# A change to a kernel

A Trainium2 kernel in Tile. Each change is traced through the code before it is run; then its result is given, and at the end why.

## The inputs

From the reference program:

~~~python
D_MODEL = 1024
BATCH = 1
SEQ = 256
DEPTH = 2
D_CONV = D_MODEL
CONV_GROUPS = 8
SHORT_CONV_K = 3
D_RNN = D_MODEL
RNN_HEADS = 4
RNN_HEAD_DIM = D_RNN // RNN_HEADS
RNN_CONV_K = 4
LRU_C = 8.0
N_BRANCH = 2
D_FF = 2816
D_IN = 3 * D_CONV + 2 * D_RNN + N_BRANCH * D_MODEL
SPLITS = (D_CONV, 2 * D_CONV, 3 * D_CONV, 3 * D_CONV + D_RNN, 3 * D_CONV + 2 * D_RNN)
ALPHA = (2.0 * DEPTH) ** 0.25
BETA = (8.0 * DEPTH) ** -0.25
LN_EPS = 1e-5
DEPTH_2 = 1
CHUNK = 64
QBLK = 128
EPS = 1e-6
REC_HEADS = 4
REC_DK = 128
REC_DV = 128
REC_W = REC_HEADS * REC_DV
ATT_HEADS = 8
ATT_DH = 64
ATT_W = ATT_HEADS * ATT_DH
IDX_HEADS = 8
IDX_DIM = 64
TOPK_MAX = 256
NUM_BUCKETS = 32
MAX_DISTANCE = 128
N_GROUPS = 4
EXPERTS_PER_GROUP = 4
N_EXPERTS = N_GROUPS * EXPERTS_PER_GROUP
TOP_K_EXPERTS = 2
D_EXPERT = 512
MIX_W = REC_W + ATT_W
D_IN_2 = int(sum(IN_SIZES))
IN_OFFSETS = tuple(int(o) for o in np.cumsum(IN_SIZES)[:-1])
_drawn_inputs = setup_inputs
def setup_inputs(seed=0):
    out = dict(first_inputs(seed))
    for name, value in second_inputs(seed + 1).items():
        if name != "x":
            out[name + "_2"] = value
    return out
def setup_inputs(seed=0):
    import zlib
    import numpy as np
    out = dict(_drawn_inputs(seed))
    spreads = {}
    factors = {'b_merge': 2.964,
     'rg_b': 6.037,
     'norm1_g_2': 3.137,
     'norm2_g_2': 8.0,
     'lb_logits_2': 8.0,
     'rec_out_g_2': 8.0,
     'q_norm_g_2': 8.0,
     'k_norm_g_2': 8.0,
     'idx_k_norm_g_2': 3.952,
     'idx_k_norm_b_2': 4.735,
     'attn_out_g_2': 8.0,
     'b_rg_2': 8.0,
     'b_re_2': 42.444}
    for name, (base, spread) in spreads.items():
        noise = np.random.default_rng([zlib.crc32(name.encode()), seed]).standard_normal(out[name].shape)
        drawn = base * np.exp(spread * noise) if base else spread * noise
        out[name] = __import__('jax').numpy.asarray(drawn.astype(out[name].dtype))
    for name, factor in factors.items():
        out[name] = (out[name] * factor).astype(out[name].dtype)
    return out
~~~

## The kernel

This version passes the check below. Parts that the changes do not touch are left out, as marked.

~~~python
import math
from collections import deque
from contextlib import ExitStack
import concourse.bass as bass
import concourse.tile as tile
from concourse import mybir
from concourse._compat import with_exitstack
F32 = mybir.dt.float32
F32R = mybir.dt.float32r
I32 = mybir.dt.int32
U8 = mybir.dt.uint8
AF = mybir.ActivationFunctionType
# ... lines 13 to 15 left out
D = 1024
S = 256
# ... lines 18 to 24 left out
NSPLIT = 6
NSTAG = 5
OFF_B, OFF_C, OFF_V, OFF_XR, OFF_YR, OFF_G = 0, 1024, 2048, 3072, 4096, 5120
Z_RQ, Z_RF, Z_RI, Z_RG, Z_AQ, Z_AK, Z_AV, Z_IQ, Z_IK = 0, 512, 1024, 1536, 2048, 2560, 3072, 3584, 4096
V_BM, V_SC, V_RC, V_RCB, V_RGB, V_AP, V_LAYER = 0, 16, 40, 72, 80, 96, 104
V_BADA = 2 * V_LAYER
V_N1 = V_BADA + 48
V_N2 = V_N1 + 8
# ... lines 33 to 39 stand in the diff
R_QG, R_KG, R_IG, R_IB, R_AO, R_RO, R_BR, NROW = 0, 64, 128, 192, 256, 768, 1280, 1300
C_IOTA, C_LT, C_MASK, C_SCAN, C_W4, NCONST = 128, 256, 384, 1408, 1664, 1668
LEVELS = (1, 2, 4, 8, 16, 32, 64)
def weight_order():
    order = []
    ada = iter(range(48))
    def fill(n):
        order.extend(("ada", next(ada)) for _ in range(n))
    def ffn(l, j):
        for p in range(NPAIR):
            order.extend([("w1", l, j, p, 0), ("w1", l, j, p, 1)])
            if 1 <= p <= NPAIR - NSTAG - 1:
                order.append(("w2", l, j, p - 1))
        for k in range(NPAIR - NSTAG - 1, NPAIR):
            order.append(("w2", l, j, k))
    def mixer(l):
        for g in range(2):
            b = 4 * g
            for i in (0, 2):
                order.extend([("in", l, OFF_YR, b + i), ("in", l, OFF_YR, b + i + 1),
# ... lines 60 to 69 stand in the diff
                order.append(("wo", l, i - 1))
        for k in range(8 - NSTAG, 8):
            order.append(("wo", l, k))
    f = iter(FILL)
    for l in range(DEPTH):
        ffn(l, 0)
        fill(next(f))
        mixer(l)
        fill(next(f))
        ffn(l, 1)
        fill(next(f))
    order.append(("zik",))
    for o in (Z_IQ, Z_RF, Z_RQ):
        order.extend(("zw", o, i) for i in range(4))
    for o in (Z_AQ, Z_AK, Z_AV, Z_RI, Z_RG):
        order.extend(("zt", o, q) for q in range(4))
    fill(next(f))
    order.extend(("wout", k) for k in range(8))
    fill(next(f))
    if len(order) % 2:
        order.append(("pad",))
    order.extend(moe_order())
    return order
def moe_order():
    def first(e):
        return [("m1", e, q) for q in range(4)] + [("m3", e, q) for q in range(4)]
    order = first(0)
    for e in range(16):
        if e < 15:
            order.extend(first(e + 1))
        order.extend(("m2", e, q) for q in range(4))
    return order
class Weights:
    def __init__(self, tc, blocks, order, raw_pool, split_pool):
        self.nc = tc.nc
        self.gp = 0
        self.blocks, self.order = blocks, order
        self.raw_pool, self.split_pool = raw_pool, split_pool
        self.nb = (len(order) + 1) // 2
        self.raw, self.split = {}, {}
# ... lines 110 to 113 left out
            t = self.raw_pool.tile([128, 2048], F32, tag="raw", name="raw")
# ... lines 115 to 123 left out
    def pump(self, n=1):
        while n > 0 and self.nsplit < len(self.order):
            h = self.nsplit
            kind = self.order[h][0]
# ... lines 128 to 136 left out
            self.nc.scalar.copy(t[:, 0], r)
            eng = self.nc.gpsimd if self.gp and h % self.gp == 0 else self.nc.vector
# ... lines 139 to 144 left out
    def take(self, *key):
        if self.order[self.ntake][0] == "pad":
            self.ntake += 1
        h = self.ntake
        assert self.order[h] == key, (self.order[h], key)
# ... lines 150 to 162 left out
def kernel_body(ctx, tc, x, blocks, vecs, lnrows, consts, rows, bias_w, wr, out, stop=None):
    nc = tc.nc
    order = weight_order()
    ctx.enter_context(tc.manual_schedule())
    cpool = ctx.enter_context(tc.tile_pool(name="cpool", bufs=1))
    raw_pool = ctx.enter_context(tc.tile_pool(name="rawp", bufs=NRAW))
    split_pool = ctx.enter_context(tc.tile_pool(name="splitp", bufs=NSPLIT))
    apool = ctx.enter_context(tc.tile_pool(name="apool", bufs=1))
    W = Weights(tc, blocks, order, raw_pool, split_pool)
    bg, bg2 = deque(), deque()
    def step(budget):
        for q in (bg, bg2):
            left = budget
            while q and left > 0:
                try:
                    left -= next(q[0])
                except StopIteration:
                    q.popleft()
    def flush():
        while bg or bg2:
            step(0.01)
    def done(n=1, pump=None, work=1.3):
        W.release(n)
        W.pump(n if pump is None else pump)
        step(work)
    xres = apool.tile([128, 2, 1024], F32, name="xres")
    ident = cpool.tile([128, 128], F32, name="ident")
    vec = cpool.tile([128, NV], F32, name="vec")
    modc = cpool.tile([128, 48], F32, name="modc")
# ... lines 192 to 196 left out
    nc.sync.dma_start(xres[:, 0], x[0, 0:128, :])
    nc.scalar.dma_start(ident, consts[:, 0:128])
    W.load()
    nc.scalar.dma_start(xres[:, 1], x[0, 128:256, :])
# ... lines 201 to 205 left out
    p1 = s1.enter_context(tc.tile_pool(name="p1", bufs=1))
# ... lines 207 to 219 left out
    def split_out(dst_hi, dst_lo, src):
        nc.scalar.copy(dst_hi, src)
        nc.vector.tensor_sub(dst_lo, src, dst_hi.bitcast(F32))
    def ws(ps, half, xT, nk=8, cols=128):
        w = half[:, :, 0:nk * cols].rearrange("p h (k c) -> p h k c", k=nk)
        for k in range(nk):
            nc.tensor.matmul(ps, w[:, 0, k], xT[:, 0, k], start=(k == 0), stop=False)
            nc.tensor.matmul(ps, w[:, 0, k], xT[:, 1, k], start=False, stop=False)
            nc.tensor.matmul(ps, w[:, 1, k], xT[:, 0, k], start=False, stop=(k == nk - 1))
# ... lines 229 to 234 left out
    fills = iter(FILL)
    ada_next = [0]
    pending = []
    scratch = [lambda name: p1.tile([128, 512], F32, tag="t512", bufs=3, name=name)]
    def fill(n):
        fill_end()
        while n > 0:
            m = min(n, 4)
            c0 = ada_next[0]
            ps = mm_tile()
            for i in range(m):
                w = W.take("ada", c0 + i).rearrange("p (k c) -> p k c", k=8)
                for k in range(8):
                    nc.tensor.matmul(ps[0:1, i * 128:i * 128 + 128], sil_c[:, k:k + 1], w[:, k], start=(k == 0), stop=(k == 7))
                W.release_raw()
            r = scratch[0]("adar")
            nc.scalar.copy(r[0:1, 0:128 * m], ps[0:1, 0:128 * m])
            pending.append((c0, m, r))
            ada_next[0] = c0 + m
            n -= m
            if n:
                fill_end()
    def fill_end():
        while pending:
            c0, m, r = pending.pop()
            ps = mm_tile()
            for i in range(m):
                nc.tensor.matmul(ps[:, i:i + 1], r[0:1, i * 128:i * 128 + 128], one1, start=True, stop=True)
            nc.vector.tensor_add(modc[:, c0:c0 + m], ps[:, 0:m], vec[:, V_BADA + c0:V_BADA + c0 + m])
# ... lines 264 to 276 stand in the diff
                                       ap=[[0, 128], [1, 2048]]).rearrange("p (a d) -> p a d", a=2))
        return g
    def ln_vec(T, acc, g):
        s = p1.tile([128, 1024], F32, tag="grp4", bufs=1, name="lns")
        st = p1.tile([128, 2, 6], F32, tag="lnst", bufs=2, name="lnst")
        mv = p1.tile([128, 4], F32, tag="lnmv", bufs=2, name="lnmv")
        for n in range(2):
            sl = slice(n * 512, n * 512 + 512)
            nc.vector.scalar_tensor_tensor(s[:, sl], xres[:, T, sl], ALPHA, acc[T][n], op0=ALU.mult, op1=ALU.add)
            nc.vector.bn_stats(st[:, n], s[:, sl])
# ... lines 287 to 289 left out
        for n in range(2):
            sl = slice(n * 512, n * 512 + 512)
            nc.vector.scalar_tensor_tensor(s[:, sl], s[:, sl], mv[:, 0:1], g[:, 0, sl], op0=ALU.subtract, op1=ALU.mult)
            nc.vector.scalar_tensor_tensor(xres[:, T, sl], s[:, sl], mv[:, 3:4], g[:, 1, sl], op0=ALU.mult, op1=ALU.add)
    def new_acc():
        return [[acc_pool.tile([128, 512], F32, tag="acc", name="acc") for _ in range(2)] for _ in range(2)]
    def tail(keys, acts, acc, vec_fn, tr_fn, first=False):
        halves = [W.take(*k) for k in keys]
        n = len(halves)
        preload(AF.Sqrt)
        for i, h in enumerate(halves):
            ts(acc, 0, h, acts[i], first and i == 0, i == n - 1)
        vec_fn(0)
        W.gp = 1
# ... lines 304 to 315 stand in the diff
        nc.scalar.activation(dst, ssum, AF.Sqrt, bias=eps[:, 1:2], scale=scale)
        nc.vector.reciprocal(dst, dst)
    def rms_in(acc, g, xT):
        xn = {}
        a1 = cpool.tile([128, 8], F32, name="a1")
        def vec_fn(T):
            ln_vec(T, acc, g)
            t = p1.tile([128, 1024], F32, tag=("gely", "xc")[T], name="xn")
            ss = p1.tile([128, 2], F32, tag="lnmv2", bufs=2, name="ss")
            nc.scalar.activation(t, xres[:, T], AF.Square, accum_out=ss[:, 0:1])
            root(ss[:, 1:2], ss[:, 0:1], 1.0 / D)
            nc.vector.tensor_scalar(t, xres[:, T], ss[:, 1:2], None, op0=ALU.mult)
            xn[T] = t
# ... lines 329 to 346 stand in the diff
        hs = {}
        def pair(p):
            ps = mm_tile()
            for u in range(2):
                h = W.take("w1", l, j, p, u)
                ws(ps[:, u * 256:u * 256 + 256], h, xT)
                W.release()
                if u == 0:
                    W.pump(1)
            sl = p1.tile([128, 512], F32, tag="t512", bufs=3, name="sl")
            nc.scalar.activation(sl[:, 0:256], ps[:, 0:256], AF.Silu)
            h32 = p1.tile([128, 256], F32, tag="t256", bufs=4, name="h32")
            nc.vector.scalar_tensor_tensor(h32, ps[:, 256:512], 0.5, sl[:, 0:256], op0=ALU.mult, op1=ALU.mult)
            W.pump(1)
            ht = p1.tile([128, 2, 256], F32R, tag="h2k", bufs=8, name="ht")
            split_out(ht[:, 0], ht[:, 1], h32)
            hs[p] = ht
            step(1.2)
        for p in range(NPAIR):
            pair(p)
            if 1 <= p <= NPAIR - NSTAG - 1:
                h = W.take("w2", l, j, p - 1)
# ... lines 369 to 372 left out
        h = W.take("w2", l, j, k)
        for T in range(2):
# ... lines 375 to 378 left out
        ks = range(NPAIR - NSTAG, NPAIR)
        if last:
            vf, tf = rms_in(acc, g, xn)
        else:
            vf, tf = (lambda T: ln_vec(T, acc, g)), (lambda T: to_xT(xn, xres[:, T], T))
        tail([("w2", l, j, k) for k in ks], [hs[k] for k in ks], acc, vf, tf)
        return xn
    def mixer(l, xT, g):
# ... lines 387 to 392 stand in the diff
            b = 4 * grp
            gely = p1.tile([128, 4, 256], F32, tag="gely", name="gely")
            xc = p1.tile([128, 4, 256], F32, tag="xc", name="xc")
            gi = p1.tile([128, 4, 256], F32, tag="gi", name="gi")
            gr = p1.tile([128, 4, 256], F32, tag="gr", name="gr")
            aa = p1.tile([128, 4, 256], F32, tag="grp4", name="aa")
            xch = {}
            for i in (0, 2):
                ps = mm_tile()
                for q in range(2):
                    h = W.take("in", l, OFF_YR, b + i + q)
                    ws(ps[:, q * 256:q * 256 + 256], h, xT)
# ... lines 405 to 407 left out
                for q in range(2):
                    h = W.take("in", l, OFF_XR, b + i + q)
                    ws(ps[:, q * 256:q * 256 + 256], h, xT)
                    done(1)
                for q in range(2):
                    f = b + i + q
                    xp = p1.tile([128, 260], F32, tag="xp", bufs=2, name="xp")
                    nc.vector.memset(xp[:, 0:3], 0.0)
                    nc.scalar.copy(xp[:, 3:259], ps[:, q * 256:q * 256 + 256])
                    o = xc[:, i + q]
                    nc.vector.tensor_scalar(o, xp[:, 0:256], col(V_RC + f), col(V_RCB + f), op0=ALU.mult, op1=ALU.add)
                    for t in range(1, 4):
                        nc.vector.scalar_tensor_tensor(o, xp[:, t:t + 256], col(V_RC + 8 * t + f), o, op0=ALU.mult, op1=ALU.add)
                    xh = p1.tile([128, 2, 256], F32R, tag="h2k", bufs=8, name="xch")
                    split_out(xh[:, 0], xh[:, 1], o)
                    xch[i + q] = xh
            def gates(hd):
                half = W.take("rg", l, 2 * grp + hd)
                w = half.rearrange("p h (g k c) -> p h g k c", g=2, k=2)
                for gt in range(2):
                    ps = mm_tile()
                    for q in range(2):
                        o = ps[:, q * 256:q * 256 + 256]
                        for k in range(2):
                            xk = xch[2 * hd + k]
                            wk = w[:, :, gt, k, q * 128:q * 128 + 128]
                            nc.tensor.matmul(o, wk[:, 0], xk[:, 0], start=(k == 0), stop=False)
                            nc.tensor.matmul(o, wk[:, 0], xk[:, 1], start=False, stop=False)
                            nc.tensor.matmul(o, wk[:, 1], xk[:, 0], start=False, stop=(k == 1))
                    dst = (gi, gr)[gt]
                    for q in range(2):
                        f = 2 * hd + q
                        nc.scalar.activation(dst[:, f], ps[:, q * 256:q * 256 + 256], AF.Sigmoid,
                                             bias=col(V_RGB + 8 * gt + b + f), scale=1.0)
                done(1)
            def lru(grp=grp, b=b, gely=gely, xc=xc, gi=gi, gr=gr, aa=aa):
                for f in range(4):
                    nc.scalar.activation(aa[:, f], gr[:, f], AF.Exp, scale=lruc[:, l, 0, b + f:b + f + 1])
                yield 0.5
                for f in range(4):
                    nc.scalar.activation(gr[:, f], gr[:, f], AF.Tanh, scale=lruc[:, l, 1, b + f:b + f + 1])
                yield 0.5
                for f in (0, 2):
                    a2 = p1.tile([128, 512], F32, tag="t512", bufs=3, name="a2")
                    av = aa[:, f:f + 2].rearrange("p a t -> p (a t)")
                    gv = gr[:, f:f + 2].rearrange("p a t -> p (a t)")
                    nc.scalar.activation(a2, av, AF.Square)
                    nc.vector.scalar_tensor_tensor(gv, a2, 1.0, gv, op0=ALU.add, op1=ALU.mult)
                    yield 0.6
                g_ = gr.rearrange("p a t -> p (a t)")
                nc.scalar.activation(g_, g_, AF.Sqrt)
                nc.vector.memset(gr[:, :, 0:1], 1.0)
                yield 1.0
                nc.vector.tensor_mul(gi, gi, xc)
                yield 1.1
                nc.vector.tensor_mul(gi, gi, gr)
                yield 1.1
                for f in range(4):
                    nc.vector.tensor_tensor_scan(xc[:, f], aa[:, f], gi[:, f], 0.0, op0=ALU.mult, op1=ALU.add)
                    yield 0.33
                nc.vector.tensor_mul(xc, xc, gely)
                yield 1.1
                split_out(hg[:, 0, b:b + 4], hg[:, 1, b:b + 4], xc)
                yield 1.1
            for i in (0, 2):
                pcs = []
                for q in range(2):
                    f = b + i + q
                    ps = mm_tile()
                    h = W.take("in", l, OFF_C, f)
                    ws(ps[:, 0:256], h, xT)
                    done(1)
                    h = W.take("in", l, OFF_V, f)
                    ws(ps[:, 256:512], h, xT)
                    done(1)
                    cs = p1.tile([128, 256], F32, tag="t256", bufs=4, name="cs")
                    nc.scalar.copy(cs, ps[:, 0:256])
                    pc = p1.tile([128, 260], F32, tag="xp", bufs=2, name="pc")
                    nc.vector.memset(pc[:, 0:2], 0.0)
                    nc.vector.tensor_mul(pc[:, 2:258], ps[:, 256:512], cs)
                    cv = p1.tile([128, 256], F32, tag="t256", bufs=4, name="cv")
                    nc.vector.tensor_scalar(cv, pc[:, 0:256], col(V_SC + f), None, op0=ALU.mult)
# ... lines 490 to 499 stand in the diff
                    ws(ps[:, q * 256:q * 256 + 256], h, xT)
                    done(1)
                for q in range(2):
# ... lines 503 to 508 stand in the diff
            ps = mm_tile()
            for q in range(2):
                h = W.take("in", l, OFF_G, 8 * q + i)
                ws(ps[:, q * 256:q * 256 + 256], h, xT)
                done(1)
            gs = p1.tile([128, 512], F32, tag="t512", bufs=3, name="gs")
            for q in range(2):
# ... lines 516 to 518 left out
            h = W.take("woc", l, i)
# ... lines 520 to 523 left out
            h = W.take("wor", l, i)
            ws(ps[:, 256:512], h, hg)
            done(1)
            m2 = p1.tile([128, 512], F32, tag="t512", bufs=3, name="m2")
            nc.vector.tensor_mul(m2, ps, gs)
            m1 = p1.tile([128, 256], F32, tag="t256", bufs=4, name="m1")
            nc.vector.tensor_add(m1, m2[:, 0:256], m2[:, 256:512])
            mt = p1.tile([128, 2, 256], F32R, tag="h2k", bufs=8, name="mt")
            split_out(mt[:, 0], mt[:, 1], m1)
            ms[i] = mt
            if 1 <= i <= 8 - NSTAG:
                h = W.take("wo", l, i - 1)
# ... lines 536 to 540 left out
        tail([("wo", l, k) for k in ks], [ms[k] for k in ks], acc,
             lambda T: ln_vec(T, acc, g), lambda T: to_xT(xn, xres[:, T], T))
        return xn
    def setup():
# ... lines 545 to 552 left out
        nc.vector.tensor_scalar(zv[2], zv[1], 2.0, None, op0=ALU.add)
# ... lines 554 to 557 left out
        nc.vector.tensor_scalar(zv[3], zv[2], 1.0 / (2 * n + 1), 1.0 / (2 * n - 1), op0=ALU.mult, op1=ALU.add)
        yield 0.6
        for k in range(n - 2, -1, -1):
            nc.vector.tensor_mul(zv[3], zv[3], zv[2])
            nc.vector.tensor_scalar(zv[3], zv[3], 1.0 / (2 * k + 1), None, op0=ALU.add)
# ... lines 563 to 565 left out
        nc.vector.scalar_tensor_tensor(zv[3], zv[3], 2.0, zv[0], op0=ALU.mult, op1=ALU.add)
# ... lines 567 to 571 left out
    def bias_rows():
        bw = p1.tile([128, 512], F32, tag="t512", bufs=3, name="bw")
        ext_s = p1.tile([128, 512], F32, tag="t512", bufs=3, name="ext_s")
        relb = p1.tile([32, 8], F32, name="relb")
        nc.gpsimd.dma_start(bw[0:32], bias_w[:, 0:512])
        nc.gpsimd.dma_start(relb, bias_w[:, 512:520])
        yield BIG
        ps = mm_tile()
        nc.tensor.matmul(ps[0:8, :], relb, bw[0:32], start=True, stop=True)
        nc.scalar.copy(ext_s[0:8], ps[0:8, :])
        nc.gpsimd.dma_start(bass.AP(tensor=scr.tensor, offset=scr.offset, ap=[[512, 8], [4096, 128], [1, 512]]),
# ... lines 583 to 591 stand in the diff
    n = 0
    for l in range(DEPTH):
        for part in range(3):
            g = load_ln(3 * l + part)
            if part == 1:
                xT = mixer(l, xT, g)
            else:
                xT = ffn(l, part // 2, xT, g, l == 1 and part == 2)
            n += 1
            if stop == n:
                for T in range(2):
                    nc.sync.dma_start(out[0, T * 128:T * 128 + 128, :], xres[:, T])
                s1.close()
                return
    s1.close()
    s2 = ExitStack()
    p2 = s2.enter_context(tc.tile_pool(name="p2", bufs=1, reuse_waits="tile"))
    def t4(shape, dt=F32, name="t4"):
# ... lines 610 to 620 stand in the diff
    lbc = p2.tile([128, 6, 4], F32, name="lbc")
    qs = p2.tile([128, 4, 256], F32, name="qs")
    ks = p2.tile([128, 4, 256], F32, name="ks")
    bs = p2.tile([128, 4, 256], F32, name="bs")
    kd = [p2.tile([128, 4, 256], F32, name=f"kd{i}") for i in range(2)]
    qd = [p2.tile([128, 4, 256], F32, name=f"qd{i}") for i in range(2)]
    atT = p2.tile([128, 2, 4, 128], F32, name="atT")
    a01 = p2.tile([128, 4, 128], F32, name="a01")
    vv = p2.tile([128, 2, 512], F32, name="vv")
    gate = p2.tile([128, 2, 512], F32, name="gate")
    av = p2.tile([128, 2, 512], F32, name="av")
    qT = p2.tile([128, 4, 256], F32, name="qT")
    kT = p2.tile([128, 4, 256], F32, name="kT")
    idx = p2.tile([128, 384], F32, name="idx")
    ikT = p2.tile([128, 256], F32, name="ikT")
    iw = p2.tile([128, 2, 8], F32, name="iw")
    gqk = p2.tile([128, 64], F32, name="gqk")
    def row_tile(o):
        r = t2("rowt")
        nc.gpsimd.dma_start(r, bass.AP(tensor=rows.tensor, offset=rows.offset + o, ap=[[0, 128], [1, 512]]))
        return r
    def prepare():
# ... lines 643 to 656 left out
        nc.vector.tensor_scalar(lbc[:, 5], lbc[:, 4], -1.0, 1.0, op0=ALU.mult, op1=ALU.add)
# ... lines 658 to 661 left out
    def index_keys(ikw):
        pt = mm_tile()
        transposes(pt, ikw, 2)
        ikd = t2("ikd")
        st = p2.tile([128, 2, 6], F32, name="ist")
        mv = p2.tile([128, 2, 4], F32, name="imv")
        for T in range(2):
# ... lines 669 to 674 left out
        for T in range(2):
# ... lines 676 to 678 left out
            nc.vector.scalar_tensor_tensor(
                ikd[:, T * 128:T * 128 + 128].rearrange("p (r d) -> p r d", r=2), a[:, None, :].to_broadcast([128, 2, 64]),
                mv[:, T, 3:4], row[:, None, R_IB:R_IB + 64].to_broadcast([128, 2, 64]), op0=ALU.mult, op1=ALU.add)
        yield BIG
        pt = mm_tile()
        transposes(pt, ikd, 2)
        nc.scalar.copy(ikT, pt[:, 0:256])
        yield 0.1
    def index_scores(iq):
        for T, nk, o, per in ((1, 256, 128, 2), (0, 128, 0, 4)):
            dst = idx[:, o:o + nk]
            for c in range(8 // per):
# ... lines 691 to 696 left out
                r = t2("relu")
                nc.scalar.activation(r, ps, AF.Relu, scale=0.125)
                for i, h in enumerate(heads):
# ... lines 700 to 703 left out
                    else:
                        nc.vector.scalar_tensor_tensor(dst, ri, w, dst, op0=ALU.mult, op1=ALU.add)
# ... lines 706 to 708 left out
        mx = p2.tile([128, 2, 8], F32, name="mx")
        for _ in range(8):
            for T, o, nk in ((0, 0, 128), (1, 128, 256)):
                nc.vector.max(mx[:, T], idx[:, o:o + nk])
                nc.vector.match_replace(idx[:, o:o + nk], mx[:, T], idx[:, o:o + nk], -3.0e38)
            yield 1.2
        nc.vector.tensor_scalar(idx, idx, -2.9e38, NEG, op0=ALU.is_gt, op1=ALU.mult)
        yield 0.3
    def decay(f):
        for h in range(4):
            nc.vector.tensor_scalar(f[:, h], f[:, h], lbc[:, 5, h:h + 1], lbc[:, 4, h:h + 1], op0=ALU.mult, op1=ALU.add)
        nc.vector.tensor_scalar(ks, f, -1.0, 1.0, op0=ALU.mult, op1=ALU.add)
        yield 1.4
# ... lines 722 to 728 stand in the diff
    def merge_level(n, lhs, rhs):
        for T in range(2):
            ps = mm_tile()
            sl = slice(T * 128, T * 128 + 128)
            for h in range(4):
                nc.tensor.matmul(ps[:, h * 128:h * 128 + 128], lhs[:, h, sl], rhs[:, h, sl], start=True, stop=True)
            nc.vector.copy_predicated(atT[:, T], mask[:, n:n + 1, :].to_broadcast([128, 4, 128]),
                                      ps.rearrange("p (h t) -> p h t", h=4))
    def across():
        K, Q = kd[1], qd[1]
        bc = bs.rearrange("p h (c t) -> p h c t", c=4)
        Kc, Qc = K.rearrange("p h (c t) -> p h c t", c=4), Q.rearrange("p h (c t) -> p h c t", c=4)
        nc.gpsimd.tensor_tensor(Kc[:, :, 0:2], bc[:, :, 0:2, 63:64].to_broadcast([128, 4, 2, 64]), bc[:, :, 0:2], op=ALU.subtract)
        nc.gpsimd.tensor_tensor(Kc[:, :, 0], Kc[:, :, 0], bc[:, :, 1, 63:64].to_broadcast([128, 4, 64]), op=ALU.add)
        nc.gpsimd.tensor_copy(Qc[:, :, 2], bc[:, :, 2])
        nc.gpsimd.tensor_tensor(Qc[:, :, 3], bc[:, :, 3], bc[:, :, 2, 63:64].to_broadcast([128, 4, 64]), op=ALU.add)
# ... lines 745 to 749 left out
    def level_in(n):
# ... lines 751 to 755 left out
        bl, br = halves(bs)
# ... lines 757 to 768 left out
    def levels():
# ... lines 770 to 781 left out
        ps = mm_tile()
        for h in range(4):
            nc.tensor.matmul(ps[:, h * 128:h * 128 + 128], kd[1][:, h, 0:128], qd[1][:, h, 128:256], start=True, stop=True)
        nc.scalar.copy(a01.rearrange("p h t -> p (h t)"), ps)
        yield 0.1
    def head_rms(src, ss, H):
        sq = t2("sq")
        nc.scalar.activation(sq, src, AF.Square)
        nc.vector.tensor_reduce(ss, sq.rearrange("p (h d) -> p h d", h=H), axis=AX.X, op=ALU.add)
# ... lines 791 to 793 left out
    def recurrence(mixT):
        rs = []
        for T in range(2):
            ps = mm_tile()
            for h in range(4):
                o = ps[:, h * 128:h * 128 + 128]
                sl = slice(h * 128, h * 128 + 128)
                nc.tensor.matmul(o, atT[:, T, h], vv[:, T, sl], start=True, stop=(T == 0))
                if T:
                    nc.tensor.matmul(o, a01[:, h], vv[:, 0, sl], start=False, stop=True)
            ss = p2.tile([128, 4], F32, tag="ss4", bufs=2, name="ss4")
            head_rms(ps, ss, 4)
            r = t2("rec")
            nc.vector.tensor_tensor(by_head(r, 4), by_head(ps, 4), ss[:, :, None].to_broadcast([128, 4, 128]), op=ALU.mult)
            nc.vector.tensor_mul(r, r, gate[:, T])
            rs.append(r)
            yield BIG
        for T in range(2):
            pt = mm_tile()
            transposes(pt, rs[T], 4)
            sl = slice(T * 128, T * 128 + 128)
            split_out(mixT[:, 0, 0:4, sl], mixT[:, 1, 0:4, sl], by_head(pt, 4))
            yield 0.6
    def qk_norm(src, dst, g):
        for T in range(2):
            ss = p2.tile([128, 8], F32, tag="ss8", bufs=2, name="ss8")
# ... lines 820 to 826 left out
        for T in range(2):
            pt = mm_tile()
            transposes(pt, src[:, T], 4)
            nc.scalar.copy(dst[:, :, T * 128:T * 128 + 128], by_head(pt, 4))
            yield 0.1
    def attention(mixT, oa):
        sums = p2.tile([128, 16], F32, name="sums")
        mxs = p2.tile([128, 16], F32, name="mxs")
        bts, lgs = {}, {}
        braw = []
        for i in range(2):
# ... lines 838 to 840 left out
            braw.append(b)
        def bias(h):
            b = braw[h // 4][:, h % 4]
            bm = p2.tile([128, 384], F32, tag="bm", bufs=2, name="bm")
# ... lines 845 to 847 left out
        def logits(h):
# ... lines 849 to 853 left out
            lg = p2.tile([128, 384], F32, tag="lg", bufs=2, name="lg")
# ... lines 855 to 861 left out
        def values(h):
            pt = mm_tile()
            transposes(pt, lgs.pop(h), 3)
            pT = p2.tile([128, 384], F32, tag="pT", bufs=2, name="pT")
            nc.scalar.copy(pT, pt[:, 0:384])
            return pT
        def products(h, pT):
            sl = slice(h * 64, h * 64 + 64)
            nc.tensor.matmul(oa[0][:, sl], pT[:, 0:128], av[:, 0, sl], start=True, stop=True)
            nc.tensor.matmul(oa[1][:, sl], pT[:, 128:256], av[:, 0, sl], start=True, stop=False)
            nc.tensor.matmul(oa[1][:, sl], pT[:, 256:384], av[:, 1, sl], start=False, stop=True)
# ... lines 873 to 890 left out
        at = []
        for T in range(2):
            a = t2("att")
            nc.vector.tensor_tensor(by_head(a, 8), by_head(oa[T], 8), sv[:, :, T:T + 1].to_broadcast([128, 8, 64]), op=ALU.mult)
            ss = p2.tile([128, 8], F32, tag="ss8", bufs=2, name="ss8")
# ... lines 896 to 898 left out
            at.append(a)
            yield 2.4
        for T in range(2):
            pt = mm_tile()
            transposes(pt, at[T], 4)
            sl = slice(T * 128, T * 128 + 128)
            split_out(mixT[:, 0, 4:8, sl], mixT[:, 1, 4:8, sl], by_head(pt, 4))
            yield 0.6
    W.gp = 3
    WORK = 1.5
    def pair_ws(off, i):
        ps = mm_tile()
        for q in range(2):
            h = W.take("zw", off, i + q)
            ws(ps[:, q * 256:q * 256 + 256], h, xT)
            done(1, work=WORK)
        return ps
    def z_ts(off):
        acc = [acc_pool.tile([128, 512], F32, tag="acc", name="zacc") for _ in range(2)]
        for q in range(4):
            half = W.take("zt", off, q)
            w = half.rearrange("p h (k c) -> p h k c", k=2)
            for T in range(2):
                for kk in range(2):
                    a = xT[:, :, 2 * q + kk, T * 128:T * 128 + 128]
# ... lines 924 to 928 left out
    bg.append(prepare())
    ps = mm_tile()
    ws(ps[:, 0:256], W.take("zik"), xT)
    done(1)
    ikw = t2("ikw")
    nc.scalar.copy(ikw[:, 0:256], ps[:, 0:256])
    iq = t4([128, 4, 256], name="iq")
    for i in (0, 2):
        ps = pair_ws(Z_IQ, i)
        nc.scalar.copy(flat(iq[:, i:i + 2]), ps)
        if i == 0:
            bg.append(index_keys(ikw))
    bg.append(index_scores(iq))
    ff = t4([128, 4, 256], name="ff")
    for i in (0, 2):
        ps = pair_ws(Z_RF, i)
        nc.scalar.activation(flat(ff[:, i:i + 2]), ps, AF.Sigmoid)
    bg2.append(decay(ff))
    for i in (0, 2):
        ps = pair_ws(Z_RQ, i)
        nc.scalar.activation(flat(qs[:, i:i + 2]), ps, AF.Silu)
    bg2.append(levels())
# ... lines 951 to 953 left out
    for off, dst in ((Z_AQ, aq), (Z_AK, ak), (Z_AV, av), (Z_RI, vv)):
        acc = z_ts(off)
        for T in range(2):
            nc.scalar.copy(dst[:, T], acc[T])
        if off == Z_AK:
            bg.append(qk_norm(aq, qT, gqk))
            bg.append(qk_norm(ak, kT, None))
    acc = z_ts(Z_RG)
    ro = row_tile(R_RO)
    for T in range(2):
# ... lines 964 to 967 left out
    bg2.append(recurrence(mixT))
    bg.append(attention(mixT, oa))
    left = next(fills)
    while bg2 or left:
        if left:
            fill(1)
# ... lines 974 to 977 left out
    for k in range(nk):
        h = W.take("wout", k)
        for T in range(2):
            ts(acc, T, h, mixT[:, :, k], k == 0, False)
            step(1.2)
        done(1, work=1.2)
    flush()
    fill_end()
    W.gp = 0
    turn_[1] = True
# ... lines 988 to 994 stand in the diff
    g2b = p3.tile([128, 1024], F32, name="g2b")
    kc3 = p3.tile([128, 256], F32, name="kc3")
    w4 = p3.tile([128, 4], F32, name="w4")
    brow = p3.tile([128, 20], F32, name="brow")
    wrs = p3.tile([128, 8, 20], F32, name="wrs")
    ones = p3.tile([128, 128], F32, name="ones")
    a2 = p3.tile([128, 8], F32, name="a2")
    h2s = p3.tile([128, 2, 2, 1024], F32R, name="h2s")
    lg = p3.tile([128, 2, 20], F32, name="rlg")
    rt = p3.tile([128, 40, 4], F32, name="rt")
    goh = p3.tile([128, 2, 4], F32, name="goh")
    cb = p3.tile([128, 2, 4], F32, name="cb")
    pos = p3.tile([128, 2, 4], F32, name="pos")
    over = p3.tile([128, 1], I32, name="over")
    Ps = p3.tile([128, 2, 4, 128], F32R, name="Ps")
    PTs = p3.tile([128, 4, 2, 128], F32R, name="PTs")
    cs = p3.tile([128, 4, 4], F32, name="cs")
    iota, lt = kc3[:, 0:128], kc3[:, 128:256]
    nc.gpsimd.dma_start(kc3, consts[:, C_IOTA:C_IOTA + 256])
    nc.gpsimd.dma_start(w4, consts[:, C_W4:C_W4 + 4])
    nc.gpsimd.dma_start(brow, bass.AP(tensor=rows.tensor, offset=rows.offset + R_BR, ap=[[0, 128], [1, 20]]))
    nc.gpsimd.dma_start(wrs, wr)
    nc.gpsimd.memset(ones, 1.0)
    def broadcast(dst, cols):
        for j in range(2):
            ps = mm_tile()
            for i in range(4):
                nc.tensor.matmul(ps[:, i * 128:i * 128 + 128], cols[:, 4 * j + i:4 * j + i + 1].to_broadcast([128, 128]), ident,
                                 start=True, stop=True)
            nc.scalar.copy(dst[:, j * 512:j * 512 + 512], ps)
    nc.vector.scalar_tensor_tensor(a2, modc[:, 32:40], 1.0, vec[:, V_N2:V_N2 + 8], op0=ALU.add, op1=ALU.mult)
    broadcast(g1b, modc[:, 16:24])
    broadcast(a2b, a2)
    broadcast(sh2b, modc[:, 24:32])
    h2s_ = {}
# ... lines 1030 to 1036 stand in the diff
        h2 = hh[:, 0]
        ss = p3.tile([128, 2], F32, tag="ss", bufs=2, name="ss")
        nc.scalar.activation(h2, xres[:, T], AF.Square, accum_out=ss[:, 0:1])
        root(ss[:, 1:2], ss[:, 0:1], 1.0 / D)
        nc.vector.scalar_tensor_tensor(h2, xres[:, T], ss[:, 1:2], a2b, op0=ALU.mult, op1=ALU.mult)
        nc.vector.tensor_add(h2, h2, sh2b)
        h2s_[T] = hh
    slot = [0]
# ... lines 1045 to 1047 left out
    def first_max(v, oh):
        m, t = r4(), r4()
        nc.vector.tensor_reduce(m[:, 0:1], v, axis=AX.X, op=ALU.max)
        nc.vector.scalar_tensor_tensor(t, v, m[:, 0:1], w4, op0=ALU.is_equal, op1=ALU.mult)
        nc.vector.tensor_reduce(m[:, 1:2], t, axis=AX.X, op=ALU.max)
        nc.vector.tensor_scalar(oh, w4, m[:, 1:2], None, op0=ALU.is_equal)
        return m[:, 0:1]
    gmax = {}
    def route(T):
        hh = h2s_[T]
        for j in range(2):
            pt = mm_tile()
            transposes(pt, hh[:, 0, j * 512:j * 512 + 512], 4)
            nc.scalar.copy(hh[:, 1, j * 512:j * 512 + 512], pt)
# ... lines 1062 to 1070 stand in the diff
        nc.scalar.activation(ge, ge, AF.Exp)
        nc.vector.tensor_scalar(es, lg[:, T, 4:8], goh[:, T, 0:1], None, op0=ALU.mult)
        for g in range(1, 4):
            nc.vector.scalar_tensor_tensor(es, lg[:, T, 4 + 4 * g:8 + 4 * g], goh[:, T, g:g + 1], es, op0=ALU.mult, op1=ALU.add)
        o1, o2, e2, w = r4(), r4(), r4(), r4()
        m1 = first_max(es, o1)
        nc.vector.scalar_tensor_tensor(e2, o1, NEG, es, op0=ALU.mult, op1=ALU.add)
        m2 = first_max(e2, o2)
        nc.vector.tensor_sub(w[:, 0:1], m2, m1)
        nc.scalar.activation(w[:, 0:1], w[:, 0:1], AF.Exp)
        nc.vector.tensor_reduce(w[:, 1:2], ge, axis=AX.X, op=ALU.add)
        nc.vector.scalar_tensor_tensor(w[:, 2:3], w[:, 0:1], 1.0, w[:, 1:2], op0=ALU.add, op1=ALU.mult)
        nc.vector.reciprocal(w[:, 2:3], w[:, 2:3])
        nc.vector.scalar_tensor_tensor(o1, o2, w[:, 0:1], o1, op0=ALU.mult, op1=ALU.add)
# ... lines 1085 to 1087 left out
    if stop == 7:
        for T in range(2):
            nc.sync.dma_start(out[0, T * 128:T * 128 + 128, :], xres[:, T])
        s3.close()
        return
    ps = mm_tile()
    nc.tensor.matmul(ps[:, 0:4], lt, goh[:, 0], start=True, stop=True)
    nc.tensor.matmul(ps[:, 4:8], lt, goh[:, 1], start=True, stop=False)
    nc.tensor.matmul(ps[:, 4:8], ones, goh[:, 0], start=False, stop=True)
    nc.tensor.matmul(ps[:, 8:12], ones, goh[:, 0], start=True, stop=False)
    nc.tensor.matmul(ps[:, 8:12], ones, goh[:, 1], start=False, stop=True)
    nc.vector.scalar_tensor_tensor(pos, ps[:, 0:8].rearrange("p (t g) -> p t g", t=2), 1.0, goh, op0=ALU.add, op1=ALU.mult)
    nc.vector.tensor_scalar(pos, pos, -1.0, None, op0=ALU.add)
# ... lines 1101 to 1105 left out
        for T in range(2):
            nc.vector.tensor_scalar(Ps[:, T, g], iota, pos[:, T, g:g + 1], None, op0=ALU.is_equal)
    def place_back(g):
        pt = mm_tile()
        for T in range(2):
            nc.tensor.transpose(pt[:, T * 128:T * 128 + 128], Ps[:, T, g].bitcast(F32), ident)
        for T in range(2):
            nc.tensor.matmul(pt[:, 256:260], Ps[:, T, g].bitcast(F32), cb[:, T], start=(T == 0), stop=(T == 1))
        nc.scalar.copy(cs[:, g], pt[:, 256:260])
        nc.scalar.copy(PTs[:, g], pt[:, 0:256].rearrange("p (t s) -> p t s", t=2))
    def experts(W, first):
        xgs, hes, hts, ys = {}, {}, {}, {}
        def gather(g):
            xg = p3.tile([128, 2, 8, 128], F32R, tag="xg", bufs=2, name="xg")
            for j in range(2):
                pt = mm_tile()
                for f in range(4):
                    sl = slice((4 * j + f) * 128, (4 * j + f) * 128 + 128)
                    o = pt[:, f * 128:f * 128 + 128]
                    for i in range(4):
                        nc.tensor.matmul(o, h2s[:, i // 2, i % 2, sl], Ps[:, i // 2, g], start=(i == 0), stop=(i == 3))
                split_out(xg[:, 0, 4 * j:4 * j + 4], xg[:, 1, 4 * j:4 * j + 4], pt.rearrange("p (k s) -> p k s", k=4))
            xgs[g] = xg
        def up(e):
            g = e // 4
            for w in ("m1", "m3"):
                ps = acc_pool.tile([128, 512], F32, tag="acc", name="hp")
                for q in range(4):
                    half = W.take(w, e, q)
# ... lines 1135 to 1141 left out
                if w == "m1":
                    s = p3.tile([128, 512], F32, tag="sl", bufs=3, name="sl")
# ... lines 1144 to 1149 left out
                else:
                    he = p3.tile([128, 512], F32, tag="he", bufs=2, name="he")
                    nc.vector.scalar_tensor_tensor(he, ps, cs[:, g, e % 4:e % 4 + 1], s, op0=ALU.mult, op1=ALU.mult)
                    hes[e] = he
        def turn(e):
# ... lines 1155 to 1157 left out
            ht = p3.tile([128, 2, 4, 128], F32R, tag="ht", bufs=2, name="ht")
            split_out(ht[:, 0], ht[:, 1], pt.rearrange("p (k s) -> p k s", k=4))
            hts[e] = ht
        def down(e):
# ... lines 1162 to 1165 left out
            for q in range(4):
                half = W.take("m2", e, q)
# ... lines 1168 to 1172 left out
        def scatter(g):
            yg = p3.tile([128, 1024], F32, tag="yg", bufs=2, name="ygs")
            yh = p3.tile([128, 2, 1024], F32R, tag="yh", name="yh")
            for n in range(2):
                sl = slice(n * 512, n * 512 + 512)
                nc.vector.tensor_mul(yg[:, sl], ys[g][n], g2b[:, sl])
                split_out(yh[:, 0, sl], yh[:, 1, sl], yg[:, sl])
# ... lines 1180 to 1182 left out
            for T in range(2):
                for n in range(2):
                    sl = slice(n * 512, n * 512 + 512)
                    pt = mm_tile()
                    nc.tensor.matmul(pt, PTs[:, g, T], yh[:, 0, sl], start=True, stop=False)
                    nc.tensor.matmul(pt, PTs[:, g, T], yh[:, 1, sl], start=False, stop=True)
                    nc.vector.tensor_add(xres[:, T, sl], xres[:, T, sl], pt)
                    if g == 3:
                        (nc.sync if n else nc.scalar).dma_start(out[0, T * 128:T * 128 + 128, sl], xres[:, T, sl])
# ... lines 1192 to 1209 left out
        for T in range(2):
# ... lines 1211 to 1216 left out
    with tc.If(flag > 0):
# ... lines 1218 to 1221 left out
        W = W2
# ... lines 1223 to 1285 left out
        same = (i[:, None] // (2 * m)) == (i[None, :] // (2 * m))
# ... lines 1287 to 1317 left out
def kernel(**inputs):
# ... lines 1319 to 1325 left out
    args = [nc.dram_tensor(k, v.shape, _mybir.dt.from_np(v.dtype), kind="ExternalInput").ap() for k, v in arrays.items()]
    args.append(nc.dram_tensor("out_0_dram", (1, S, D), F32, kind="ExternalOutput").ap())
# ... lines 1328 to 1331 left out
~~~

## The check

Each version is built for the chip and then run in the instruction-level simulator with its race detector on. The run must end, and the outputs must be finite and agree with the reference within bounds. A version can fail by a data race, a semaphore race, a deadlock, NaN or inf, wrong values, a read of memory that it has not written, or a refusal by the build. The simulator fills memory that was never written with NaN and refuses most reads of bytes that still belong to an earlier tile. Tile gives a tile its slot at its first write; tiles of one tag take their slots in the order in which the code first writes them, while other ready work may be reordered; a deadlock over slots is found when the kernel is built.

## Change 1, to the kernel above

~~~diff
--- before.py
+++ after.py
@@ -33,7 +33,7 @@
 V_C = V_N2 + 8
 V_LB = V_C + 8
 NV = V_LB + 8
-FILL = (3, 4, 4, 4, 4, 7, 14, 8)
+FILL = (4, 4, 4, 4, 4, 7, 13, 8)
 NEG = -1.0e30
 BUCKETS = (8, 12, 16, 23, 32, 46, 64, 91)
 BIG = 99.0
@@ -60,10 +60,10 @@
                               ("in", l, OFF_XR, b + i), ("in", l, OFF_XR, b + i + 1)])
             for i in (0, 2):
                 order.extend([("in", l, OFF_C, b + i), ("in", l, OFF_V, b + i),
-                              ("in", l, OFF_C, b + i + 1), ("in", l, OFF_V, b + i + 1)])
+                              ("in", l, OFF_C, b + i + 1), ("in", l, OFF_V, b + i + 1),
+                              ("in", l, OFF_B, b + i), ("in", l, OFF_B, b + i + 1)])
                 if i == 0:
                     order.extend([("rg", l, 2 * g), ("rg", l, 2 * g + 1)])
-                order.extend([("in", l, OFF_B, b + i), ("in", l, OFF_B, b + i + 1)])
         for i in range(8):
             order.extend([("in", l, OFF_G, i), ("in", l, OFF_G, 8 + i), ("woc", l, i), ("wor", l, i)])
             if 1 <= i <= 8 - NSTAG + 0:
@@ -264,13 +264,19 @@
     def new_xT():
         return apool.tile([128, 2, 8, 256], F32R, tag="xT", name="xT")
     def to_xT(xT, src, T):
+        todo = []
         for j in range(2):
             pt = mm_tile()
             for i in range(4):
                 nc.tensor.transpose(pt[:, i * 128:i * 128 + 128], src[:, (4 * j + i) * 128:(4 * j + i + 1) * 128], ident)
             ptv = pt.rearrange("p (k t) -> p k t", k=4)
-            split_out(xT[:, 0, 4 * j:4 * j + 4, T * 128:T * 128 + 128],
-                      xT[:, 1, 4 * j:4 * j + 4, T * 128:T * 128 + 128], ptv)
+            hi, lo = (xT[:, i, 4 * j:4 * j + 4, T * 128:T * 128 + 128] for i in range(2))
+            nc.scalar.copy(hi, ptv)
+            todo.append((lo, ptv, hi))
+        def after():
+            for lo, ptv, hi in todo:
+                nc.vector.tensor_sub(lo, ptv, hi.bitcast(F32))
+        return after
     def load_ln(i):
         g = p1.tile([128, 2, 1024], F32, tag="lng", name="lng")
         nc.gpsimd.dma_start(g, bass.AP(tensor=lnrows.tensor, offset=lnrows.offset + i * 2048,
@@ -304,12 +310,15 @@
         for i, h in enumerate(halves):
             ts(acc, 1, h, acts[i], first and i == 0, i == n - 1)
             done(1, pump=1 if i < 3 else 0, work=0)
-        tr_fn(0)
+        after = tr_fn(0)
         vec_fn(1)
-        fill(next(fills))
+        nf = next(fills)
+        fill(min(nf, 4))
+        after()
+        fill(nf - min(nf, 4))
         W.pump(1)
         W.gp = 0
-        tr_fn(1)
+        tr_fn(1)()
         fill_end()
         W.pump(n)
     def root(dst, ssum, scale):
@@ -329,18 +338,23 @@
         def tr_fn(T):
             if T == 0:
                 nc.vector.scalar_tensor_tensor(a1, modc[:, 8:16], 1.0, vec[:, V_N1:V_N1 + 8], op0=ALU.add, op1=ALU.mult)
+            pts = []
             for j in range(2):
                 pt = mm_tile()
-                h = p1.tile([128, 512], F32, tag="t512", bufs=3, name="hn")
+                pts.append(pt)
                 for i in range(4):
                     f = 4 * j + i
                     nc.tensor.transpose(pt[:, i * 128:i * 128 + 128], xn[T][:, f * 128:f * 128 + 128], ident)
-                for i in range(4):
-                    f = 4 * j + i
-                    nc.vector.tensor_scalar(h[:, i * 128:i * 128 + 128], pt[:, i * 128:i * 128 + 128],
-                                            a1[:, f:f + 1], modc[:, f:f + 1], op0=ALU.mult, op1=ALU.add)
-                split_out(xT[:, 0, 4 * j:4 * j + 4, T * 128:T * 128 + 128],
-                          xT[:, 1, 4 * j:4 * j + 4, T * 128:T * 128 + 128], h.rearrange("p (k t) -> p k t", k=4))
+            def after():
+                for j in range(2):
+                    h = p1.tile([128, 512], F32, tag="t512", bufs=3, name="hn")
+                    for i in range(4):
+                        f = 4 * j + i
+                        nc.vector.tensor_scalar(h[:, i * 128:i * 128 + 128], pts[j][:, i * 128:i * 128 + 128],
+                                                a1[:, f:f + 1], modc[:, f:f + 1], op0=ALU.mult, op1=ALU.add)
+                    split_out(xT[:, 0, 4 * j:4 * j + 4, T * 128:T * 128 + 128],
+                              xT[:, 1, 4 * j:4 * j + 4, T * 128:T * 128 + 128], h.rearrange("p (k t) -> p k t", k=4))
+            return after
         return vec_fn, tr_fn
     def ffn(l, j, xT, g, last):
         acc = new_acc()
@@ -387,6 +401,7 @@
         v0 = l * V_LAYER
         def col(o):
             return vec[:, v0 + o:v0 + o + 1]
+        W.gp = 3
         za = p1.tile([128, 2, 8, 256], F32R, tag="za", name="za")
         hg = p1.tile([128, 2, 8, 256], F32R, tag="hg", name="hg")
         for grp in range(2):
@@ -490,10 +505,6 @@
                     for t in range(1, 3):
                         nc.vector.scalar_tensor_tensor(cv, pc[:, t:t + 256], col(V_SC + 8 * t + f), cv, op0=ALU.mult, op1=ALU.add)
                     pcs.append(cv)
-                if i == 0:
-                    gates(0)
-                    gates(1)
-                    bg.append(lru())
                 ps = mm_tile()
                 for q in range(2):
                     h = W.take("in", l, OFF_B, b + i + q)
@@ -503,6 +514,10 @@
                     f = b + i + q
                     nc.vector.tensor_mul(pcs[q], ps[:, q * 256:q * 256 + 256], pcs[q])
                     split_out(za[:, 0, f], za[:, 1, f], pcs[q])
+                if i == 0:
+                    gates(0)
+                    gates(1)
+                    bg.append(lru())
         acc = new_acc()
         ms = {}
         for i in range(8):
@@ -583,9 +598,9 @@
                             ext_s[0:8, None, :].to_broadcast([8, 128, 512]))
         yield 0.1
     xT = new_xT()
-    to_xT(xT, xres[:, 0], 0)
+    to_xT(xT, xres[:, 0], 0)()
     W.pump(1)
-    to_xT(xT, xres[:, 1], 1)
+    to_xT(xT, xres[:, 1], 1)()
     W.pump(NSPLIT)
     bg.append(setup())
     bg.append(bias_rows())
@@ -610,11 +625,11 @@
         return p2.tile(shape, dt, tag="t4", bufs=4, name=name)
     def t2(name="t2"):
         return p2.tile([128, 512], F32, tag="t2", bufs=4, name=name)
-    scratch[0] = t2
+    scratch[0] = lambda name: p2.tile([1, 128], F32, tag="adar", name=name)
     mraw = t4([128, 1024], name="mraw")
     nc.gpsimd.dma_start(mraw, consts[:, C_MASK:C_MASK + 1024])
-    scan1 = p2.tile([128, 256], F32, name="scan1")
-    nc.gpsimd.dma_start(scan1, consts[:, C_SCAN:C_SCAN + 256])
+    scan1 = p2.tile([128, 128], F32, name="scan1")
+    nc.gpsimd.dma_start(scan1, consts[:, C_SCAN:C_SCAN + 128])
     row = p2.tile([128, 256], F32, name="row")
     nc.gpsimd.dma_start(row, bass.AP(tensor=rows.tensor, offset=rows.offset, ap=[[0, 128], [1, 256]]))
     mask = p2.tile([128, 8, 128], U8, name="mask")
@@ -722,7 +737,9 @@
         nc.scalar.activation(f, f, AF.Ln)
         yield 1.0
         for h in range(4):
-            nc.vector.tensor_tensor_scan(bs[:, h], scan1, f[:, h], 0.0, op0=ALU.mult, op1=ALU.add)
+            for T in range(2):
+                sl = slice(T * 128, T * 128 + 128)
+                nc.vector.tensor_tensor_scan(bs[:, h, sl], scan1, f[:, h, sl], 0.0, op0=ALU.mult, op1=ALU.add)
         yield 1.4
     def flat(t):
         return t.rearrange("p h t -> p (h t)")
@@ -988,7 +1005,7 @@
     s2.close()
     s3 = ExitStack()
     p3 = s3.enter_context(tc.tile_pool(name="p3", bufs=1, reuse_waits="tile"))
-    scratch[0] = lambda name: p3.tile([128, 512], F32, tag="sl", bufs=3, name=name)
+    scratch[0] = lambda name: p3.tile([1, 512], F32, tag="adar", name=name)
     g1b = p3.tile([128, 1024], F32, tag="yg", bufs=2, name="g1b")
     a2b = p3.tile([128, 1024], F32, tag="yg", bufs=2, name="a2b")
     sh2b = p3.tile([128, 1024], F32, name="sh2b")
@@ -1030,7 +1047,7 @@
     def mix_vec(T):
         for n in range(2):
             sl = slice(n * 512, n * 512 + 512)
-            t = scratch[0]("mx")
+            t = p3.tile([128, 512], F32, tag="sl", bufs=3, name="mx")
             nc.vector.tensor_mul(t, acc[T][n], g1b[:, sl])
             nc.vector.tensor_add(xres[:, T, sl], xres[:, T, sl], t)
         hh = p3.tile([128, 2, 1024], F32, tag="xg", bufs=2, name="hh")
@@ -1062,9 +1079,12 @@
         ps = mm_tile()
         for k in range(8):
             nc.tensor.matmul(ps[:, 0:20], hh[:, 1, k * 128:k * 128 + 128], wrs[:, k], start=(k == 0), stop=(k == 7))
-        nc.vector.tensor_add(lg[:, T], ps[:, 0:20], brow)
-        gmax[T] = first_max(lg[:, T, 0:4], goh[:, T])
-        split_out(h2s[:, T, 0], h2s[:, T, 1], hh[:, 0])
+        nc.scalar.copy(h2s[:, T, 0], hh[:, 0])
+        def after():
+            nc.vector.tensor_add(lg[:, T], ps[:, 0:20], brow)
+            gmax[T] = first_max(lg[:, T, 0:4], goh[:, T])
+            nc.vector.tensor_sub(h2s[:, T, 1], hh[:, 0], h2s[:, T, 0].bitcast(F32))
+        return after
     def weigh(T):
         ge, es = r4(), r4()
         nc.vector.tensor_scalar(ge, lg[:, T, 0:4], gmax[T], None, op0=ALU.subtract)
~~~

### Trace

**1. The hunks in order.**
- `FILL` moves one unit from entry 6 to entry 0.
- `weight_order` puts the `rg` pair after the two `OFF_B` blocks.
- `to_xT` splits its work: the ScalarE copy stays, and the VectorE subtraction moves into a returned `after`.
- `tail` runs `fill(min(nf, 4))`, then `after()`, then the rest.
- `rms_in` defers its affine and split, holding two PSUM tiles in `pts`.
- `mixer` sets `W.gp = 3` and moves `gates` and `bg.append(lru())` past the B projection.
- The two start calls of `to_xT` gain `()`.
- `scratch[0]` becomes `[1,128]` in p2 and `[1,512]` in p3, tag `adar`, one buffer.
- `scan1` halves and the scan runs per T.
- `mix_vec` takes tag `sl` directly.
- `route` defers the routing additions and the low half of `h2s`.

**2. FILL and modc.** The old sum is 3+4+4+4+4+7+14+8 = 48. The new sum is 4+4+4+4+4+7+13+8 = 48, which equals `iter(range(48))`.

Does any column get read before it is made? `a1` and `rms_in` read `modc` 0 to 15. Before the sixth tail, 20 columns are done, and each tail ends in `fill_end()`. The printed p3 broadcasts read up to column 39, and 20+7+13 = 40 with `fill_end()` before `s2.close()`. The columns exist in time.

**3. Weight order against takes.** The new list per group and `i` is C, V, C, V, B, B, then for `i == 0` rg, rg. The kernel takes C, V for q=0, C, V for q=1, B twice, then `gates(0)` and `gates(1)`, which take `("rg", l, 2 * grp + hd)`. For grp=1 these are rg 2 and 3, the same as `2 * g` and `2 * g + 1`. The `assert self.order[h] == key` holds, and the list length is unchanged.

**4. Is lru still finished in time?** `lru` is now appended later. If its code were emitted after group 1 first writes `gely`, the one-buffer tag would wait on a later reader. After group 1, `ws(ps[:, 256:512], h, hg)` reads `hg`.

The yields are run with budget 1.3 per `done`:
- Step 1: 0.5+0.5+0.6.
- Step 2: 0.6+1.0.
- Step 3: 1.1+1.1.
- Step 4: 4×0.33 = 1.32.
- Step 5: 1.1, then 1.1, which includes the `split_out` into `hg`.

Five steps are needed. After the append, the `i = 2` trip has four `done(1)` for C and V and two for B, so six. All of lru is emitted before group 1 starts, and in group 1 before the G loop. Its inputs `gi` and `gr` are written by `gates` before the append. The margin has shrunk but is enough, given that `bg` holds nothing else in front. `setup` and `bias_rows` were queued before the first ffn, whose pairs each call `step(1.2)`, long before `mixer`.

**5. Tiles held across the moved gates.** The four `xch` tiles now live through B. Tag `h2k` has 8 buffers, and no other writer sits between. `pcs` holds two of the four `t256` buffers and is consumed by `split_out(za...)` before `gates`. No slot is short.

**6. W.gp = 3.** The engine line picks GpSimd for every third half. Its weight subtraction lies in raw and split tiles, in SBUF by the default pool space, and the same path already runs with `W.gp = 1` and `3`. The Trainium skill (PSUM page) bars GpSimd only from PSUM. `tail` ends with `W.gp = 0`, so the value does not leak into the ffn.

**7. PSUM tiles held by the deferred work.** In a tail, `tr_fn(0)` takes two `mm_tile` tiles, then `fill(4)` takes a third before `after()` reads the first two. Could the third wait for them? `pending` is empty at the start, so no fourth is needed. `mm_tile` is in the omitted lines, so its count cannot be read. Two accumulator rows by two columns take four of the eight banks, which leaves room for four. No printed line shows fewer than three.

For `nf = 7`, `after()` runs before `fill(3)`, so the first two are then free. For `route`, only `ps` is held, because both `pt` were copied out.

**8. t512 in the last tail.** The order of first writes is: adar r1, hn0, hn1, then `fill(3)` calls `fill_end()` (r1 free), r2, then for T=1 hn0', hn1'. At most three are live: r1, hn0, hn1, then r2 with two hn. Three buffers suffice, and each reuse follows its predecessor's last reader in code order.

**9. Data read by the closures.** `to_xT` stores `(lo, ptv, hi)` per j, so no late binding occurs, and its generator is unpacked at once. `rms_in`'s `after` has its own `j`, and `T` and `pts` belong to that call. `vec_fn(1)` writes `xres[:, 1]`, not what T=0 reads.

Each subtraction has at most one PSUM input, which the skill's PSUM page permits. `tr_fn(1)()` and the two start calls run the closure. Every printed `tr_fn` returns one, as does `route`.

**10. route.** `after` captures `ps`, `hh` and `T`. `hh` has tag `xg` with two buffers, one per T, so neither is displaced. `gmax` and `goh` are filled by `after()` for T=0 before `tr_fn(1)()`. The number of `r4()` calls is unchanged. `h2s[:, T, 0]` is written by ScalarE before VectorE reads it, and Tile orders the two. The call of `weigh` is in omitted lines. The printed `tail` completes both closures.

**11. adar tiles.** In p2, printed calls are `fill(1)`, so `r[0:1, 0:128]` fits `[1,128]`. In p3, `fill(4)` uses 512 columns. With one buffer, each `fill` first runs `fill_end()`, which reads the old r before the new one is written. With nf=8 the second `fill(4)` does the same. Only partition 0 is read, and ScalarE wrote it.

In p2, 512 bytes added match 512 removed from `scan1`. In p3, 2 KiB is added: its printed tiles come to about 89 KB against about 95 KB in p2, which occupies the space earlier, so growth has cover.

**12. Scan.** Both halves now use the first 128 factors and start at 0.0. Is the pattern periodic? `across` forms `bc[..., 0:2, 63:64] - bc` and adds chunk 1's end to chunk 0, and chunk 2's end to chunk 3. That is right only for sums restarting every 64. Position 128 is such a restart, so an initial of 0.0 gives the same `bs`. The constant's builder is omitted. The operands are plain `[128,128]` SBUF slices.

**13. Weighing.** No step leads to a failure. The riskiest new access is lru's `hg` and `gely` after the later append, closed by six `done(1)` against five needed. Next is the third PSUM tile in `tail`, whose pool size is unseen. The forecast is a pass.

Verdict before the run: it passes the check (chance of passing: 87 in 100).

### Result

The version passed the check.

## Why change 1 passed

A near version deadlocked:

~~~text
DeadlockException: Deadlock detected!
Tile raw_14757 (needed by I-14758, InstDMACopy from kernel.py::115) is waiting for a slot of tag 'raw' (without tag= or offset=, a tile's tag is its name) of pool 'rawp' (bufs=5); all of that tag's slots are held by raw_14457, raw_14529, raw_14601, raw_14667, raw_14709.
Tile sq_14743 (needed by I-14744, InstActivation from kernel.py::802) is waiting for a slot of tag 't2' of pool 'p2' (bufs=4); all of that tag's slots are held by adar_14738, att_14716, att_14740, rowt_14714.
If the tiles on a line above must be live at the same time, raise bufs= for their tag or give some of them another tag.
  line 1344, in kernel: with _tile.TileContext(nc) as tc:
~~~

From that version to this one:

~~~diff
--- before.py
+++ after.py
@@ -313,6 +313,8 @@
         after = tr_fn(0)
         vec_fn(1)
-        fill(next(fills))
+        nf = next(fills)
+        fill(min(nf, 4))
         after()
+        fill(nf - min(nf, 4))
         W.pump(1)
         W.gp = 0
@@ -624,9 +626,9 @@
     def t2(name="t2"):
         return p2.tile([128, 512], F32, tag="t2", bufs=4, name=name)
-    scratch[0] = t2
+    scratch[0] = lambda name: p2.tile([1, 128], F32, tag="adar", name=name)
     mraw = t4([128, 1024], name="mraw")
     nc.gpsimd.dma_start(mraw, consts[:, C_MASK:C_MASK + 1024])
-    scan1 = p2.tile([128, 256], F32, name="scan1")
-    nc.gpsimd.dma_start(scan1, consts[:, C_SCAN:C_SCAN + 256])
+    scan1 = p2.tile([128, 128], F32, name="scan1")
+    nc.gpsimd.dma_start(scan1, consts[:, C_SCAN:C_SCAN + 128])
     row = p2.tile([128, 256], F32, name="row")
     nc.gpsimd.dma_start(row, bass.AP(tensor=rows.tensor, offset=rows.offset, ap=[[0, 128], [1, 256]]))
@@ -736,5 +738,7 @@
         yield 1.0
         for h in range(4):
-            nc.vector.tensor_tensor_scan(bs[:, h], scan1, f[:, h], 0.0, op0=ALU.mult, op1=ALU.add)
+            for T in range(2):
+                sl = slice(T * 128, T * 128 + 128)
+                nc.vector.tensor_tensor_scan(bs[:, h, sl], scan1, f[:, h, sl], 0.0, op0=ALU.mult, op1=ALU.add)
         yield 1.4
     def flat(t):
@@ -1002,5 +1006,5 @@
     s3 = ExitStack()
     p3 = s3.enter_context(tc.tile_pool(name="p3", bufs=1, reuse_waits="tile"))
-    scratch[0] = lambda name: p3.tile([128, 512], F32, tag="sl", bufs=3, name=name)
+    scratch[0] = lambda name: p3.tile([1, 512], F32, tag="adar", name=name)
     g1b = p3.tile([128, 1024], F32, tag="yg", bufs=2, name="g1b")
     a2b = p3.tile([128, 1024], F32, tag="yg", bufs=2, name="a2b")
@@ -1044,5 +1048,5 @@
         for n in range(2):
             sl = slice(n * 512, n * 512 + 512)
-            t = scratch[0]("mx")
+            t = p3.tile([128, 512], F32, tag="sl", bufs=3, name="mx")
             nc.vector.tensor_mul(t, acc[T][n], g1b[:, sl])
             nc.vector.tensor_add(xres[:, T, sl], xres[:, T, sl], t)
~~~

The riskiest place was the drain of the fill rows during attention. `fill` leaves its `r` in `pending`, read only by the next `fill_end()`. In the near version `scratch[0] = t2`, so that row held one of four `t2` slots. The message names the holders: `adar_14738`, `att_14716`, `att_14740` and `rowt_14714`, with `sq_14743` waiting.

The two `att` tiles stay in `at` until both transposes, and the `sq` in question comes before them. Likely the pending row was the loop's last: its reader, `fill_end()`, stands after the `wout` products and `flush()`, behind TensorE work that needs attention's result. Hence a cycle. The blocked `raw_14757` is probably a consequence.

Here `scratch[0] = lambda name: p2.tile([1, 128], F32, tag="adar", name=name)` takes the row out of `t2`, leaving `sq` a slot. Each later row is safe in its single buffer because `fill` first runs `fill_end()`. The halved `scan1` frees 512 bytes per partition for it.

The kernel before also used `t2`, with 14 fills where this has 13. Likely another fill followed there and freed the row; not run in isolation. The rule, that a slot is released only after its tile's last access, is Tile's; the message shows only which tiles still held the slots.

On a chip. No chip run of this version is shown, and a pass in the simulator leaves that open.

The trace in hindsight. The forecast was right, but the trace never named the risk the near version shows. Step 11 came closest: it proved the new `adar` buffer safe through `fill_end()`, yet did not ask what the row had occupied in `t2`.

Recounted and holding: 48 fills, 40 columns before the printed p3 broadcasts, five steps for `lru` against six `done(1)`, three live `t512` tiles, 512 bytes each way in p2, about 95 KB against 89 KB.

Step 7 could not read the `mm_tile` pool size, and step 12 rested on the omitted scan builder. Step 6 rested on the omitted subtraction. The pass settles all three for the check.

To carry over. When a change alters how many deferred rows are made or which tag they use, list every tile of that tag live at its tightest moment, including a row whose reader is issued only after the waiting work.
